# A change to a kernel

A Trainium2 kernel in Tile. Each change is traced through the code before it is run; then its result is given, and at the end why.

## The inputs

From the reference program:

~~~python
D_MODEL = 1024
BATCH = 1
SEQ = 1024
DEPTH = 2
EPS = 1e-6
ROPE_THETA = 10000.0
MASK_VALUE = -1e30
DN_HEADS = 4
DN_DK = 128
DN_DV = 128
DN_CONV = 4
DN_CHUNK = 64
SC_CHANNELS = 512
SC_CONV = 3
HG_HEADS = 4
HG_DK = 128
HG_DV = 128
HG_CHUNK = 64
SWA_PATTERNS = ((128, 1), (512, 4), (2048, 16))
SWA_HEADS = 4
SWA_DH = 128
FFN_HIDDEN = -(-8 * D_MODEL // (3 * 256)) * 256
DN_W = DN_HEADS * DN_DK
DN_VW = DN_HEADS * DN_DV
AB_SPLITS = (2 * DN_W + DN_VW, DN_VW, DN_HEADS, DN_HEADS, SC_CHANNELS, SC_CHANNELS, SC_CHANNELS)
AB_IN = sum(AB_SPLITS)
AB_OUT = DN_VW + SC_CHANNELS
HG_W = HG_HEADS * HG_DK
HG_VW = HG_HEADS * HG_DV
SWA_W = len(SWA_PATTERNS) * SWA_HEADS * SWA_DH
CD_SPLITS = (HG_W, HG_W, HG_VW, HG_VW, SWA_W, SWA_W, SWA_W)
CD_IN = sum(CD_SPLITS)
CD_OUT = HG_VW + SWA_HEADS * SWA_DH
N_EVEN = (DEPTH + 1) // 2
N_ODD = DEPTH // 2
kernel_name = 'hybrid_deltanet_shortconv_hgrn2_dilated_swa'
_drawn_inputs = setup_inputs
def setup_inputs(seed: int = 0) -> dict:
    key = jax.random.key(seed)
    keys = iter(jax.random.split(key, 24))
    f32 = jnp.float32
    def dense(shape, fan_in):
        return jax.random.normal(next(keys), shape, f32) * (fan_in ** -0.5)
    def gain(shape):
        return 1.0 + 0.02 * jax.random.normal(next(keys), shape, f32)
    x = jax.random.normal(next(keys), (BATCH, SEQ, D_MODEL), f32)
    norm_mix_g = gain((DEPTH, D_MODEL))
    norm_ffn_g = gain((DEPTH, D_MODEL))
    norm_final_g = gain((D_MODEL,))
    ab_w_in = dense((N_EVEN, D_MODEL, AB_IN), D_MODEL)
    dn_conv_w = dense((N_EVEN, DN_CONV, 2 * DN_W + DN_VW), DN_CONV)
    dn_a_log = jnp.log(jax.random.uniform(next(keys), (N_EVEN, DN_HEADS), f32, 1.0, 16.0))
    dt = jnp.exp(jax.random.uniform(next(keys), (N_EVEN, DN_HEADS), f32, math.log(1e-3), math.log(1e-1)))
    dn_dt_bias = dt + jnp.log(-jnp.expm1(-dt))
    dn_norm_g = gain((N_EVEN, DN_DV))
    sc_conv_w = dense((N_EVEN, SC_CONV, SC_CHANNELS), SC_CONV)
    ab_w_out = dense((N_EVEN, AB_OUT, D_MODEL), AB_OUT)
    cd_w_in = dense((N_ODD, D_MODEL, CD_IN), D_MODEL)
    hg_lower_bounds = 0.1 * jax.random.normal(next(keys), (N_ODD, HG_W), f32)
    hg_norm_g = gain((N_ODD, HG_DV))
    cd_w_out = dense((N_ODD, CD_OUT, D_MODEL), CD_OUT)
    ffn_w_gate = dense((DEPTH, D_MODEL, FFN_HIDDEN), D_MODEL)
    ffn_w_up = dense((DEPTH, D_MODEL, FFN_HIDDEN), D_MODEL)
    ffn_w_down = dense((DEPTH, FFN_HIDDEN, D_MODEL), FFN_HIDDEN)
    return {'x': x, 'norm_mix_g': norm_mix_g, 'norm_ffn_g': norm_ffn_g, 'norm_final_g': norm_final_g,
            'ab_w_in': ab_w_in, 'dn_conv_w': dn_conv_w, 'dn_a_log': dn_a_log, 'dn_dt_bias': dn_dt_bias,
            'dn_norm_g': dn_norm_g, 'sc_conv_w': sc_conv_w, 'ab_w_out': ab_w_out,
            'cd_w_in': cd_w_in, 'hg_lower_bounds': hg_lower_bounds, 'hg_norm_g': hg_norm_g,
            'cd_w_out': cd_w_out, 'ffn_w_gate': ffn_w_gate, 'ffn_w_up': ffn_w_up, 'ffn_w_down': ffn_w_down}
def setup_inputs(seed=0):
    import zlib
    import numpy as np
    out = dict(_drawn_inputs(seed))
    spreads = {}
    factors = {'norm_ffn_g': 3.262, 'norm_final_g': 2.998, 'dn_norm_g': 7.178, 'hg_norm_g': 8.0}
    for name, (base, spread) in spreads.items():
        noise = np.random.default_rng([zlib.crc32(name.encode()), seed]).standard_normal(out[name].shape)
        drawn = base * np.exp(spread * noise) if base else spread * noise
        out[name] = jnp.asarray(drawn.astype(out[name].dtype))
    for name, factor in factors.items():
        out[name] = (out[name] * factor).astype(out[name].dtype)
    return out
~~~

## The kernel

This version passes the check below. Parts that the changes do not touch are left out, as marked.

~~~python
from contextlib import ExitStack
import numpy as np
import concourse.bass as bass
import concourse.tile as tile
from concourse import mybir
from concourse._compat import with_exitstack
F32 = mybir.dt.float32
F32R = mybir.dt.float32r
I32 = mybir.dt.int32
AF = mybir.ActivationFunctionType
ALU = mybir.AluOpType
PSUM = bass.MemoryType.PSUM
DRAM = bass.MemoryType.DRAM
MULT, ADD, SUB, MAX, MIN = ALU.mult, ALU.add, ALU.subtract, ALU.max, ALU.min
# ... lines 15 to 40 left out
def hybrid_trunk_kernel(ctx: ExitStack, tc: tile.TileContext, x_t, w_all, w_down, w_ba, vecs, c_f, c_i, c_rope, out):
    nc = tc.nc
    V, S, G, T = nc.vector, nc.scalar, nc.gpsimd, nc.tensor
# ... lines 44 to 67 left out
    onec = const.tile([P, 8], F32, name="onec")
    V.memset(onec, 1.0)
# ... lines 70 to 108 left out
    class Trunk:
# ... lines 110 to 126 left out
        def piece(self, half, d, eng=None, cols=ALL, n=None):
# ... lines 128 to 139 left out
            else:
                (eng or G).tensor_tensor(a, a, q, op=ADD)
        def rms(self, half, cols=ALL, between=lambda: None):
# ... lines 143 to 155 left out
            G.tensor_tensor(r, v, mhalf[:, 0:n], op=ALU.pow)
# ... lines 157 to 188 left out
    class Up:
        early = False
        def __init__(self, layer, left):
# ... lines 192 to 197 left out
            self.x, self.y, self.z, self.u2, self.g1, self.c22 = {}, {}, {}, {}, {}, {}
# ... lines 199 to 225 left out
        def sums(self, a, b):
            s = self.left.tile([P, DM], F32, tag="s", name="ws", bufs=1)
            G.tensor_tensor(s[:, HT:], b[:, :HT], b[:, HT:], op=ADD)
            G.tensor_tensor(s[:, :HT], s[:, HT:], a[:, :HT], op=SUB)
            return s
        def sums_late(self, a, b, s):
            G.tensor_tensor(b[:, :HT], a[:, :HT], b[:, :HT], op=SUB)
            G.tensor_tensor(a[:, HT:], a[:, HT:], s[:, :HT], op=SUB)
# ... lines 234 to 251 left out
        def snap(self, f):
            g = self.g1[f] = self.gate()
# ... lines 254 to 257 left out
        def gate11(self, f):
            S.activation(self.g1[f], self.g1[f], AF.Silu)
# ... lines 260 to 276 left out
        def add22(self, f):
            c = self.c22[f] = self.kept(f >= 3, "c22")
# ... lines 279 to 282 left out
        def end21(self, f, t4):
# ... lines 284 to 286 left out
            V.tensor_tensor(h, self.g1.pop(f), x, op=MULT)
            dma(self.hid[0, f], h)
            self.tiles[f] = [h]
        def end12(self, f, b22):
# ... lines 291 to 296 left out
            G.tensor_tensor(h, h, self.c22.pop(f), op=MULT)
# ... lines 298 to 468 left out
        def turn(self, tr, row, b11, b21, hx, close, left, right):
# ... lines 470 to 491 left out
            sub(G, u0[:, :HT], g0[:, :HT], u0[:, :HT])
            sub(G, g0[:, HT:], g0[:, HT:], s[:, :HT])
# ... lines 494 to 513 left out
                    if c is lo:
                        between()
            def high(t, src, cs=(lo, hi)):
                for c in cs:
                    S.copy(t[0][:, c, :], src[:, c, :])
            def rest(t, src):
                for c in (lo, hi):
                    sub(V, t[1][:, c, :], src[:, c, :], t[0][:, c, :].bitcast(F32))
            tr.scale(1, row, pb, (0,))
            g = [self.snap(0)]
            low = self.prepared(0, u0, "s3", "a22")
            s = self.left.tile([P, DM], F32, tag="s", name="ws", bufs=1)
            sub(G, s[:, HT:], ga[:, HT:], sa[:, :HT])
            tr.scale(1, row, pb, (1, 2, 3))
            self.upper(a1)
            comb(t1, a0, a1, a0)
            low()
            u1 = self.raw("u", 1)
            tr.scale(1, row, pb, range(KH, KT))
            low = self.prepared(0, g0, None, "s4")
            low()
            u2 = self.raw("u", 2)
            sub(G, u1[:, :HT], ga[:, :HT], u1[:, :HT])
            rest(t1, a0)
            self.p5(0, t1, psm())
            self.p5(1, t1, psm())
            g.append(self.snap(1))
            comb(t2, a0, b1, a0)
            rest(t2, a0)
            self.add11(0, g[0])
            g.append(self.snap(2))
            high(b22, b1)
            V.tensor_tensor(sa[:, HT:], u2[:, :HT], u2[:, HT:], op=ADD)
            sub(V, sa[:, :HT], sa[:, HT:], w2[:, :HT])
            low = self.prepared(2, sa, "s2", "s1")
            sub(G, w2[:, HT:], w2[:, HT:], sa[:, :HT])
            sub(G, u2[:, :HT], w2[:, :HT], u2[:, :HT])
            self.p6(0, t2)
            comb(t3, a1, b1, a1, low)
            self.p6(1, t2)
            rest(t3, a1)
            self.p5(2, t1, psg())
            low = self.prepared(1, u1, "s3", "a22")
            comb(t4, b0, b0, a0, low)
            self.p6(2, t2)
            rest(t4, b0)
            rest(b22, b1)
            close()
            self.right = right("up")
            self.ends((ga, sa, s), u2, w2, g, t3, t4, b22)
            return b22, t3, t4
        def upper(self, b12):
            pass
        def ends(self, one, u2, w2, g, t3, t4, b22):
            s1 = one[2]
            us = [self.take()]
            self.first = [self.hidden()]
            self.p7(0, t3)
            self.add22(0)
            us.append(self.take())
            self.right.tile([P, 32], F32, name="pad")
            self.p7(1, t3)
            self.add22(1)
            self.add11(1, g[1])
            self.gate11(0)
            self.gate11(1)
            low = self.prepared(1, s1, None, "s4", us[0])
            low()
            low = self.prepared(2, u2, "s3", "a22", us[1])
            low()
            self.add11(2, g[2])
            self.part(2, w2, None, "s4")
            a, b = self.raw("g", 3), self.raw("u", 3)
            low = self.prepared(3, a, "a11", "a12")
            self.end(0, t4, b22)
            low()
            s = self.sums(a, b)
            self.w3 = a, b, s
            self.gate11(2)
            self.end(1, t4, b22)
# ... lines 594 to 601 stand in the diff
            self.qk = {f[1:]: dr.tile([2, P, 2, HT], F32, name=f"qk{i}") for i, f in enumerate(self.HEADS) if f[0] == "k"}
            self.bkq = {(h, half): dr.tile([3, P, HT], F32, name=f"bkq{h}{half}") for h in range(4) for half in range(2)}
            self.b12 = dr.tile([P, KH, HT], F32, name="b12")
            self.units = {f: {} for f in range(n)}
            self.x, self.y, self.z, self.u2, self.g1, self.c22 = {}, {}, {}, {}, {}, {}
            self.snaps = self.right = None
        def src(self, kind, f):
            f = self.HEADS[f]
            if f[0] == "k":
                return w_all[W_AT["cd", (16 if kind == "g" else 28) + f[1] * 4 + f[2]]]
            return w_all[W_AT["cd", (4 if kind == "g" else 0) + f[1]]]
        def upper(self, b12):
            dma(self.b12, b12)
        def bounds(self, hp):
            self.lb, self.omlb = hp.tile([P, 4], F32, name="lb"), hp.tile([P, 4], F32, name="omlb")
            es2 = hp.tile([P, 8], F32, name="lbe")
            e, s2 = es2[:, 0:4], es2[:, 4:8]
            raw = vec[:, R_LB:R_LB + 4]
            V.tensor_tensor(e, raw, raw, op=SUB)
            S.activation(e, e, AF.Exp)
            V.reciprocal(s2, e)
            V.tensor_tensor(e, e, s2, op=MULT)
            V.tensor_tensor(self.lb, e, e, op=SUB)
            V.tensor_scalar(self.omlb, self.lb, -1.0, 1.0, op0=MULT, op1=ADD)
        def turned(self):
            return self.right.tile([P, HT], F32, tag="r", name="r", bufs=2)
        def done(self, f, i, half, c, psum=False):
            kind = self.HEADS[f]
            if kind[0] == "k":
                return self.roped(self.qk[kind[1:]][i, :, half], kind[1], half, c, psum)
            if i == 0:
                return self.forget(self.bkq[kind[1], half], kind[1], c)
            return self.query(self.bkq[kind[1], half], c, psum)
        def roped(self, dst, p, half, c, psum):
            t = slice(half * HT, (half + 1) * HT)
            r = self.turned()
            S.copy(r[0:64], c[64:128])
            S.copy(r[64:128], c[0:64])
            G.tensor_tensor(r, r, self.rope[:, 1, t], op=MULT)
            V.tensor_tensor(c, c, self.rope[:, 0, t], op=MULT)
            yield
            if p == 0:
                d = r if psum else c
                V.tensor_tensor(d, c, r, op=ADD)
            else:
                n = (None, 4, 16)[p]
                d = self.scratch("d")
                V.tensor_tensor(d.rearrange("p (r i) -> p i r", r=n), c.rearrange("p (i r) -> p i r", r=n),
                                r.rearrange("p (i r) -> p i r", r=n), op=ADD)
            dma(dst, d)
            yield
        def forget(self, dst, h, c):
            r = self.turned()
            G.tensor_scalar(c, c, -44.0, None, op0=MAX)
            S.activation(r, c, AF.Exp, scale=-1.0)
            G.tensor_scalar(c, r, 1.0, None, op0=ADD)
            yield
            V.reciprocal(c, c)
            d = self.scratch("d")
            G.tensor_tensor(d, r, c, op=MULT)
            yield
            S.activation(r, c, AF.Ln, scale=self.omlb[:, h:h + 1], bias=self.lb[:, h:h + 1])
            S.activation(d, d, AF.Copy, scale=self.omlb[:, h:h + 1])
            dma(dst[1], d)
            yield
            for j in range(4):
                t = slice(j * P, (j + 1) * P)
                V.tensor_tensor_scan(c[:, t], onec[:, 0:1].to_broadcast([P, P]), r[:, t], 0.0, op0=MULT, op1=ADD)
            dma(dst[0], c)
            yield
        def query(self, dst, c, psum):
            r = self.turned()
            S.activation(r, c, AF.Tanh, scale=0.5)
            yield
            d = r if psum else c
            V.scalar_tensor_tensor(d, r, 1.0, c, op0=ADD, op1=MULT)
            dma(dst[2], d)
            yield
        def add22(self, f):
            c = self.c22[f] = self.kept(f >= 2, "c22")
            S.copy(c, self.x[f])
            V.tensor_tensor(c, c, self.z[f], op=ADD)
        def row2(self, f, t4):
            x = self.x.pop(f)
            self.prod(x, f, "a22", t4, first=False)
            return self.done(f, 1, 0, x, True)
        def row1(self, f, b22):
            z = self.z.pop(f)
            self.prod(z, f, "s4", b22, first=False)
            del self.units[f]
            h = self.u2.pop(f)
            V.tensor_tensor(h, h, z, op=ADD)
            return self.done(f, 0, 1, h)
        def ends(self, one, u2, w2, g, t3, t4, b22):
            us = [self.take()]
            self.rope = self.right.tile([P, 2, T_LEN], F32, name="rope")
            dma(self.rope, c_rope)
            us.append(self.take())
            self.right.tile([P, 32], F32, name="pad")
            self.p7(0, t3)
            self.add22(0)
            self.p7(1, t3)
            self.add22(1)
            self.add11(1, g[1])
            low = self.prepared(1, one[2], None, "s4", us[0])
            low()
            g0 = self.done(0, 0, 0, self.g1.pop(0))
            next(g0)
            low = self.prepared(2, u2, "s3", "a22", us[1])
            low()
            self.add11(2, g[2])
            next(g0)
            self.part(2, w2, None, "s4")
            a, b = self.raw("g", 3), self.raw("u", 3)
            low = self.prepared(3, a, "a11", "a12")
            g1 = self.done(1, 0, 0, self.g1.pop(1))
            next(g1)
            x0 = self.row2(0, t4)
            low()
            next(g1)
            next(x0)
            s = self.sums(a, b)
            self.w3 = a, b, s
            z0 = self.row1(0, b22)
            next(x0)
            next(z0)
            c0 = self.done(0, 1, 1, self.c22.pop(0))
            x1 = self.row2(1, t4)
            next(z0)
            next(c0)
            next(x1)
# ... lines 733 to 739 stand in the diff
                b22, t3, t4 = self.turn(tr, row, b11, b21, hx, close, left, right)
            t1, t2 = self.t12
            n, self.tail = len(self.HEADS), iter(())
            with tc.manual_schedule(engines={E.PE, E.DVE, E.Activation, E.Pool, E.SP}):
                self.p7(2, t3)
                for f in range(3, n):
                    self.pair(f, n, b11, b21, b22, t1, t2, t3, t4)
            return [[b11, b21], [t1, b22]]
        def pair(self, f, count, b11, b21, b22, t1, t2, t3, t4):
            n = f + 1
            more = n < count
            self.p1(f, b11)
            self.add22(f - 1)
            c = self.done(f - 1, 1, 1, self.c22.pop(f - 1))
            if f == 3:
                a, b, s = self.w3
                self.sums_late(a, b, s)
                self.part_b(3, s)
            else:
                self.part_d(f, self.a)
            if more:
                an = self.raw("g", n, n % 3 == 1) if f == 3 else self.next
                if f > 3:
                    bn = self.raw("u", n, n % 3 == 2)
            else:
                low = [self.left.tile([P, DM], F32, tag=t, name="raw", bufs=1) for t in ("spare", "s")]
                for i, raw in enumerate(low):
                    dma(raw.rearrange("p (k t) -> p k t", k=2), self.b12[:, 2 * i:2 * i + 2])
                raws = [ring.tile([P, DM], F32, tag="raw", name="raw", bufs=2) for _ in range(2)]
                for i, raw in enumerate(raws):
                    dma(raw, w_all[W_AT["cd", 8 + i]])
            next(c)
            self.p2(f, b21, psm())
            g = self.snap(f)
            next(self.tail, None)
            if f == 3:
                bn = self.raw("u", n)
                self.part_c(3, b)
                self.part_d(3, a)
            next(c)
            self.add11(f, g)
            next(self.tail, None)
            if more:
                s = self.sums(an, bn)
            g = self.done(f, 0, 0, self.g1.pop(f))
            next(g)
            x = self.row2(f - 1, t4)
            next(x)
            if more:
                self.part_a(n, an)
            z = self.row1(f - 1, b22)
            next(x)
            next(g)
            if more:
                self.sums_late(an, bn, s)
            self.p6(f, t2)
            next(z)
# ... lines 797 to 813 stand in the diff
                return
            next(z)
            for i, raw in enumerate(low):
                raw = raw.rearrange("p (k t) -> p k t", k=2)
                split(t1[0][:, 2 * i:2 * i + 2], t1[1][:, 2 * i:2 * i + 2], raw)
            self.p7(f, t3)
            self.add22(f)
            c = self.done(f, 1, 1, self.c22.pop(f))
            next(c)
            x = self.row2(f, t4)
            next(x)
            next(c)
            z = self.row1(f, b22)
            next(x)
            next(z)
            self.first = []
            for raw in raws:
                self.first.append(unit())
                split(self.first[-1][:, 0, :], self.first[-1][:, 1, :], raw)
            next(z)
            next(z, None)
    def down(layer, up, tr, hx, hr, src, step, after):
        NK = NF // 2
        places = iter("hhxxxx" "hhhhxx" "hhxxxx" "hhhhxx" "hhxxxx" "xxhhhh")
        x = [up.bank, psm(), psm(), psm()]
        z = [psg(), psg(), psu(), psu()]
        def weights(src, n):
            w = unit()
            raw = ring.tile([P, DM], F32, tag="raw", name="raw", bufs=2)
            dma(raw[:, 0:n], src)
            split(w[:, 0, 0:n], w[:, 1, 0:n], raw[:, 0:n])
            return w
        def operand(src, i):
            n = min(2, NK - 2 * i)
            p, b = (hx, 6) if next(places) == "x" else (hnp, 8)
            q = p.tile([P, KH, HT], F32R, tag="hn", name="hidq", bufs=b)
            raw = hr.tile([P, 2, HT], F32, tag="hr", name="hr", bufs=2)
            dma(raw[:, 0:n], src[2 * i:2 * i + n].rearrange("f p t -> p f t"))
            split(q[:, 0:n, :], q[:, 2:2 + n, :], raw[:, 0:n])
            return q
        def add(half, d, o, cols=ALL, done=True):
            h = tr.at(half, d)[:, cols]
            with tc.high_priority(offset=100):
                V.tensor_tensor(h, h, o[:, cols], op=ADD)
            if done:
                after(half, d, cols)
        def last(part, d):
            a, b = slice(0, HT // 2), slice(HT // 2, HT)
            with tc.manual_schedule(engines={mybir.EngineType.PE}):
                oa, ob = psu(), psm()
                part(oa, range(NK), a)
                add(1, d, oa, a)
                part(ob, range(3), b)
                r = tr.rms(1, a)
                part(ob, range(3, 7), b)
                scaled(1, a, tr.spread(r))
                part(ob, range(7, NK), b)
                add(1, d, ob, b)
                scaled(1, b, tr.spread(tr.rms(1, b)))
        def s1_done(q):
            if layer == 1 and q == 3:
                add(1, q, z[q], done=False)
        def s3_done(q):
            add(1, q + 4, x[q], done=False)
            add(1, q + 4, z[q])
        wd, sd = w_down[layer], up.sums_d
        b1, b2 = slice(0, NK), slice(NK, NF)
        products = (
            (wd[0, 0], up.hid[0, b1], x, True, lambda q: add(0, q, x[q], done=False)),
            (wd[0, 1], up.hid[0, b2], z, True, lambda q: add(0, q, z[q])),
            (sd[3], up.ts[0], z, True, s1_done),
            (sd[0], up.ts[1], x, False, lambda q: add(1, q, x[q], done=False)),
            (sd[2], up.ts[2], x, False, s3_done),
            (wd[1, 1], up.ts[3], x, False, lambda q: add(0, q + 4, x[q])),
            (sd[1], up.hid[1, b2], z, False, lambda q: add(1, q, z[q])))
        ops = {0: up.lead}
        for n, (w_src, _, banks, new, then) in enumerate(products):
            ops[n + 1] = []
            ws = {} if n else dict(enumerate(up.lead_w))
            def at(t):
                if t // 8 not in ws:
                    m = min(DM, ND - t // 8 * DM)
                    ws[t // 8] = weights(w_src[:, t // 8 * DM:t // 8 * DM + m], m)
                return ws[t // 8], slice(t % 8 * P, (t % 8 + 1) * P)
            for q in range(4):
                def part(o, ks, cols=ALL, first=new):
                    for k in ks:
                        w, c = at(q * NK + k)
                        b = ops[n][k // 2]
                        mm3(o[:, cols], [(w[:, 0, c], w[:, 1, c], b[:, k % 2, cols], b[:, 2 + k % 2, cols])],
                            first and k == 0, k == NK - 1, skip_group_check=True)
                        t = q * NK + k
                        if t % 7 == 3 and t < 42 and n + 1 < len(products):
# ... lines 907 to 937 left out
    def mixer_ab(hn, rb, hp, tr, first, second, close):
# ... lines 939 to 952 left out
        def lead(o, half, carry=None):
            xp = fp.tile([P, 3 + HT], F32, tag="xp", name="xp", bufs=3)
            if half == 0:
                G.memset(xp[:, 0:3], 0.0)
            else:
                G.tensor_copy(xp[:, 0:3], carry)
# ... lines 959 to 978 left out
        with ExitStack() as es:
# ... lines 980 to 983 left out
            sc_names = ("beta", "g", "gc", "gl", "c1", "c2", "cu", "gt", "rk", "rq", "bk")
# ... lines 985 to 990 left out
            def scalars():
                with ExitStack() as e2:
# ... lines 993 to 1008 left out
                    V.tensor_scalar(t1, ba[:, :, 0:4], -80.0, None, op0=MAX)
# ... lines 1010 to 1013 left out
                    V.tensor_scalar(t2, t1, 0.0, None, op0=MAX)
# ... lines 1015 to 1029 left out
                    g2 = sca["g"].rearrange("p c h -> p (c h)")
                    T.matmul(o[:, 0:32], tri, g2, start=True, stop=True)
                    T.matmul(o[:, 32:64], ones, g2, start=True, stop=True)
# ... lines 1033 to 1044 left out
                    V.tensor_scalar(sca["c1"], sca["beta"], 0.5, None, op0=MULT)
# ... lines 1046 to 1057 left out
            def short_conv(tick):
# ... lines 1059 to 1063 left out
                for hh in range(2):
                    wb = wload(("abg", 2 * hh), ("abg", 2 * hh + 1))
                    for i in range(2):
# ... lines 1067 to 1069 left out
                        G.memset(cs[:, 0:2], 0.0)
# ... lines 1071 to 1094 left out
            if True:
# ... lines 1096 to 1098 left out
                def conv_silu(h, which, w, half, carry, d):
# ... lines 1100 to 1102 left out
                    if half == 0:
                        G.tensor_copy(carry[:, which, :], xp[:, HT:])
# ... lines 1105 to 1116 left out
                def chunk_mats(h, half, kk, v):
# ... lines 1118 to 1133 left out
                    G.tensor_tensor(r8, n8, mhalf[:, 0:8], op=ALU.pow)
# ... lines 1135 to 1200 left out
            def inverses():
# ... lines 1202 to 1216 left out
                with ExitStack() as e2:
# ... lines 1218 to 1231 left out
                    G.memset(y, 0.0)
                    G.memset(y.rearrange("p a b -> p (a b)")[:, 0:1024:33], 1.0)
# ... lines 1234 to 1246 left out
                    for i in range(2):
                        yts.append(xp_.tile([P, 4, P], F32, name=f"yt{i}"))
                        G.memset(yts[i], 0.0)
                        x64s.append(xp_.tile([64, 4, 64], F32, name=f"x64{i}"))
                        G.memset(x64s[i], 0.0)
# ... lines 1252 to 1255 left out
            def delta(yd, xd, load_al, load_cx):
# ... lines 1257 to 1264 left out
                def level1(c, lv):
# ... lines 1266 to 1271 left out
                    z1 = z1s[c] = bt("z1", [4, 32])
                    for r in (0, 64):
                        V.tensor_copy(z1[r:r + 32], lv[r:r + 32, 0:P].rearrange("p (h t) -> p h t", h=4))
                    for b in range(4):
                        G.tensor_copy(yt[b * 32:(b + 1) * 32, :, b * 32:(b + 1) * 32],
                                      yd[b * 32:(b + 1) * 32, e0:e0 + 4, :])
                    for b in range(2):
                        G.tensor_copy(x64[b * 32:(b + 1) * 32, :, b * 32:(b + 1) * 32],
                                      xd[b * 32:(b + 1) * 32, e0:e0 + 4, :])
                def level2(c, lv):
                    yt, x64, z1 = yts[c % 2], x64s[c % 2], z1s.pop(c)
                    for h in range(4):
                        for r in (0, 64):
                            T.matmul(lv[r:r + 32, 256 + h * 32:256 + (h + 1) * 32], xd[r:r + 32, c * 4 + h, :],
                                     z1[r:r + 32, h, :], start=True, stop=True)
# ... lines 1287 to 1302 left out
                def level4(c, lv):
# ... lines 1304 to 1313 left out
                    V.tensor_tensor(ys[c], yt, hb(sca["c1"][:, c, :]), op=MULT)
# ... lines 1315 to 1362 left out
                def gated(c):
# ... lines 1364 to 1370 left out
                    G.tensor_tensor(rr, ss, mhalf[:, 0:4], op=ALU.pow)
# ... lines 1372 to 1422 left out
    def mixer_cd(hn, hp, pairs):
# ... lines 1424 to 1428 left out
        with ExitStack() as es:
# ... lines 1430 to 1447 left out
            G.memset(attn, 0.0)
# ... lines 1449 to 1463 left out
            def hgrn(h, half, states):
                b, kk, q = raws.pop(2 * h + half)
                def decayed(bs):
# ... lines 1467 to 1478 left out
                    else:
                        S.activation(mb[:, :, 1, :], mb[:, :, 1, :], AF.Exp)
                        G.tensor_copy(mb[:, :, 0, :], kb[:, :, 0, :])
# ... lines 1482 to 1521 left out
                for r in range(4):
                    z = slice(r * 32, (r + 1) * 32)
                    G.tensor_copy(attn[z, :, z], ac[z])
# ... lines 1525 to 1581 left out
                G.tensor_tensor(rr, ss, mhalf[:, 0:4], op=ALU.pow)
# ... lines 1583 to 1646 left out
            class Attend:
# ... lines 1648 to 1674 left out
                def scores(self, n):
# ... lines 1676 to 1681 left out
                    for j, jj, m, z in self.blocks(n):
# ... lines 1683 to 1685 left out
                        S.activation(s[:, z], s[:, z], AF.Exp, scale=-1.0, bias=nm, accum_out=self.st[:, j, 1:2])
                def short_scores(self, n):
# ... lines 1688 to 1696 left out
                    for x in range(2):
# ... lines 1698 to 1700 left out
                        S.activation(s[:, z], s[:, z], AF.Exp, scale=-1.0, bias=nm,
# ... lines 1702 to 1845 left out
            for i in range(2):
                diag.append(tl(f"dp{i}", (256,)))
                G.memset(diag[i], 0.0)
# ... lines 1849 to 1872 left out
        S.activation(hi, x, AF.Copy, scale=g)
        V.scalar_tensor_tensor(lo, x, g, hi.bitcast(F32), op0=MULT, op1=SUB)
# ... lines 1875 to 1928 left out
        S.activation(h, h, AF.Copy, scale=vec[:, R_FIN + d:R_FIN + d + 1])
# ... lines 1930 to 2055 left out
~~~

## The check

Each version is built for the chip and then run in the instruction-level simulator with its race detector on. The run must end, and the outputs must be finite and agree with the reference within bounds. A version can fail by a data race, a semaphore race, a deadlock, NaN or inf, wrong values, a read of memory that it has not written, or a refusal by the build. The simulator fills memory that was never written with NaN and refuses most reads of bytes that still belong to an earlier tile. Tile gives a tile its slot at its first write; tiles of one tag take their slots in the order in which the code first writes them, while other ready work may be reordered; a deadlock over slots is found when the kernel is built. The race detector takes semaphore waits and drains, with what follows from them, as order. Queue order serves between TensorE's matmuls and transposes, except in the row-tile case below; on another engine it does not order a compute instruction's write after an earlier compute instruction's read, whatever the distance. It also counts as data races, when nothing orders them, two engines on one PSUM bank and 32-partition quadrant, reads included; two matmuls from different row tiles of one tiling mode into one bank and quadrant; and two Pool instructions in which different Q7 cores both read or both write the same 16 partitions, the cores being counted from each operand's start partition. A wait on an engine's compute instruction covers its earlier compute instructions. Most reads of SBUF or PSUM bytes last written under another tensor's name are refused, padding included.

## Change 1, to the kernel above

~~~diff
--- before.py
+++ after.py
@@ -594,8 +594,8 @@
             self.block_load()
     class Pairs(Up):
         early = True
-        HEADS = (("k", 0, 0), ("k", 0, 1), ("k", 0, 2), ("k", 0, 3), ("f", 0), ("k", 1, 0), ("k", 1, 1), ("f", 1),
-                 ("k", 1, 2), ("k", 1, 3), ("f", 2), ("k", 2, 0), ("k", 2, 1), ("f", 3), ("k", 2, 2), ("k", 2, 3))
+        HEADS = (("k", 0, 0), ("k", 0, 1), ("k", 0, 2), ("k", 0, 3), ("k", 1, 0), ("k", 1, 1), ("f", 0), ("k", 1, 2),
+                 ("k", 1, 3), ("f", 1), ("k", 2, 0), ("k", 2, 1), ("f", 2), ("k", 2, 2), ("f", 3), ("k", 2, 3))
         def __init__(self, left):
             self.left, self.n = left, 0
             n = len(self.HEADS)
@@ -733,7 +733,7 @@
             z1 = self.row1(1, b22)
             next(c0)
             next(x1)
-            self.spill = (z1, self.done(1, 1, 1, self.c22.pop(1)), self.done(2, 0, 0, self.g1.pop(2)))
+            self.spill = (self.done(1, 1, 1, self.c22.pop(1)), z1, self.done(2, 0, 0, self.g1.pop(2)))
         def run(self, tr, row, b11, b21, hx, close, left, right):
             E = mybir.EngineType
             with tc.manual_schedule(engines={E.PE, E.DVE, E.Activation, E.Pool}):
@@ -797,17 +797,16 @@
             self.p5(f, t1, psg())
             if more:
                 self.part_b(n, s)
-                if f == 3:
-                    z1, c1, g2 = self.spill
-                    for x in (z1, z, c1, z1, g2, c1):
-                        next(x)
-                    z = g2
                 next(g, None)
                 if n + 1 < count:
                     self.next = self.raw("g", n + 1, (n + 1) % 3 == 1)
                 self.part_c(n, bn)
                 next(z)
                 next(g, None)
+                if f in (3, 4, 5):
+                    x = self.spill[f - 3]
+                    next(x)
+                    next(x)
                 self.tail = z
                 self.a = an
                 self.p7(f, t3)
~~~

### Trace

1. The diff, hunk by hunk.
- Hunk 1 reorders `HEADS`. The "f" heads move from indices 4, 7, 10, 13 to 6, 9, 12, 14. It touches `src`, `done`, the DRAM tiles `self.qk` and `self.bkq`, and the use of tags "r" (`bufs=2`) and `scratch("d")`.
- Hunk 2 swaps the first two entries of `self.spill`: now (c1, z1, g2).
- Hunk 3 removes the block that ran the spill in `pair(3)` and the line `z = g2`. It adds two `next(x)` on `self.spill[f - 3]` for f = 3, 4, 5. It touches tag "r", the tiles `c22[1]`, `u2[1]`, `g1[2]`, and `self.tail`.

2. Hunk 1, indexing. `src` picks weights by `f[0]`, `f[1]`, `f[2]`. `done` stores to `self.qk[kind[1:]]` or `self.bkq[kind[1], half]`. Both are keyed by the head tuple, not the position. Only the name `qk{i}` follows the index. All twelve "k" tuples and four "f" tuples are still present once each. Indices 0 to 3 and 15 are unchanged. No two "f" heads are adjacent: 12 and 14 have ("k", 2, 2) between them.

3. Step counts of the generators. `roped` has 2 yields, `query` 2, `forget` 4. All three call `self.turned()` in their first step, and the first write of `r` falls in that step. The last read of `r` is in step 2 for `roped` and `query`. In `forget` it is in step 4, the scan. In `pair(f)`: `c` = (f-1, 1, 1), `x` = (f-1, 1, 0), `g` = (f, 0, 0), `z` = (f-1, 0, 1). For an "f" head, `g` and `z` are `forget`.

4. Does every generator finish, without a bare `next` past its end?
- `c`: two `next(c)`. `x`: two `next(x)`.
- `g`: two bare calls, then two `next(g, None)`, so 4 steps are available.
- `z`: one call after `p6`, one after `part_c`, then two `next(self.tail, None)` in the following trip.
- At f = 3 the old code advanced `z` inside the removed block and rebound it to `g2`. Now `next(z)` after `part_c` is step 2 of head 2, a `roped`, which completes it.
- Spill entries belong to heads 1, 1 and 2, all "k". Each gets exactly 2 calls. In `ends`, `z1 = self.row1(1, b22)` is only created; no `next(z1)` is printed there.
- Last trip, f = 15: `z` is head 14, ("f", 3), a `forget` with 4 steps. `more` is false. The printed calls are `next(z)` after `p6` and `next(z)` after the `return`. Then `z = self.row1(f, b22)` rebinds the name. `self.tail = z` stands inside `if more:` and is skipped. Head 14 half 1 therefore gets 2 of its 4 steps.

5. What the missing steps hold. Step 3 of `forget` ends in `dma(dst[1], d)` and step 4 in `dma(dst[0], c)`. Here `dst` is `self.bkq[3, 1]`. Plane 2 is written by `query` through `c` in the same trip, with both steps run. Planes 0 and 1 of `bkq31` have no writer. In the old order head 14 was ("k", 2, 2), whose 2 steps fit the two calls, and the last "f" head was 13, whose `z` ran in trip 14 and finished through `self.tail` in trip 15.

6. Who reads them? `hgrn` unpacks `b, kk, q = raws.pop(2 * h + half)`, three items matching the three planes. The load that fills `raws` is left out. `bkq` has shape [3, P, HT] per (h, half), and h = 3, half = 1 is one of the eight keys, so `b` and `kk` for that key come from DRAM that nothing wrote. This is certain on every schedule once the run reaches it.

7. Does the build stop earlier on tag "r"? Two slots, first writes in code order. Trip with an "f" head, f = 6:
- `c` writes r1 and releases it at its step 2.
- The tail is a finished `roped`.
- `g` step 1 takes r2, held until step 4. `x` step 1 takes r3, last read at `next(x)` after `row1`.
- `z` step 1 takes r4, after r3's last read. Live: r2, r4.
- `g` steps 3 and 4 release r2, `z` step 2 releases r4.
At most two are live.

8. Trip 7, where `z` is `forget`. `g` and `x` overlap as two tiles, and both finish before `z` step 1. `z` holds one slot into trip 8. There `c` takes the other, and the order is c1, tail 3, c2, tail 4. Both slots are free before `g` starts. The pair of trips 12 to 14 follows the same pattern: in trip 14 the tail of head 12 ends before `g` of head 14 starts.

9. Spill and tag "r". In trips 3, 4, 5 heads 2 to 5 are "k". At the new position `g` finished at its second call and `z` finished one line above. The spill entry runs both steps back to back with both slots free. The move of ("f", 0) to index 6 keeps a `forget` out of these trips.

10. Trip 15 and the abandoned `r`. Its accessors are the Exp, `G.tensor_scalar(c, r, 1.0, ...)` and `G.tensor_tensor(d, r, c, op=MULT)`. A tile is released after all its traced accessors, so the slot returns after step 2. The scratch `d` has one write and no reader, and is released likewise. The later `c`, `x`, `z` of head 15 run c1, x1, c2, z1, x2, two live at most. No slot cycle arises here.

11. Longer lifetimes. `c22[1]` is now consumed late in trip 3, `u2[1]` in trip 4, `g1[2]` in trip 5, where all three were consumed in trip 3 before. Could a later tile of the same tag need the slot before the release is issued under `manual_schedule`? `snap(f)` allocates `g1[3]`, `g1[4]`, `g1[5]` through `self.gate()` while `g1[2]` is live. `g1[3]` is done in trip 3 and `g1[4]` in trip 4, so two are live at a time. In the old order `snap(3)` also preceded `g2`, giving two. `add22` uses `self.kept(f >= 2, "c22")`, so head 1 takes the other branch from heads 2 onward. The bodies of `gate`, `kept`, `add11` and the place where `u2` is allocated are left out, so this question stays open.

12. Legality and order. No new instruction form or operand appears; apart from the two steps that head 14 half 1 misses (step 4), the same generator steps are issued at other points. Each stays on pool tiles whose dependencies Tile tracks. For p = 0 the spill entries write `d = c` in place with `psum` false and use no scratch tile.

13. Weighing. The fault from steps 4 to 6 follows from printed lines and holds on every schedule: `bkq[3, 1]` planes 0 and 1 are never stored and are later consumed by `hgrn`. A slot deadlock from step 11 would come first, at build, but it is only possible and rests on unseen lines. Never-written memory holds NaN, so the fault could surface as NaN downstream; the first event is the load of unwritten DRAM itself. The forecast is a failure by a read of memory never written, with NaN as the second most likely report.

Verdict before the run: it reads memory that it has not written, or goes out of bounds (chance of passing: 4 in 100).

### Result

The version produced NaN or inf.

~~~text
NonfiniteError: bkq31_9328 has 65536 nan elements, 100%
~~~

## Trying a fix

Steps 4 to 6 found it: `bkq31` is `self.bkq[3, 1]`, and 65536 is P * HT, 128 * 512, one plane of its three. The last trip must finish `z` before `row1(f, b22)` rebinds it; draining there keeps the new `HEADS` whole.

~~~diff
--- before.py
+++ after.py
@@ -813,4 +813,6 @@
                 return
             next(z)
+            next(z, None)
+            next(z, None)
             for i, raw in enumerate(low):
                 raw = raw.rearrange("p (k t) -> p k t", k=2)
~~~

Head 14 now gets all four `forget` steps, so planes 1 and 0 of `bkq[3, 1]` are stored. The other "f" heads finish through `self.tail`. The added steps follow step 2 directly, before head 15 takes any further "r" tile, so `z` holds one slot and nothing allocates between. The remaining risk is a fault that the NaN hid, such as a race or a slot conflict near the closing trip; the failing version was built, which makes a slot deadlock less likely. Chance of passing: 88 in 100.

The patched version passed the check.

The run confirms that planes 0 and 1 of `bkq[3, 1]` are now stored in time, with no race or slot fault; the patched version was not run on a chip. The patch cures the fault and keeps the whole change. The original kernel gives the `z` of its head 14 no more calls than its `roped` needs, and no other printed place needs mending.

## Why change 1 failed

The rule comes from the code: a generator's stores are issued only if it is advanced past them. Each trip must therefore give a generator as many `next` calls as it has steps with work, or hand it on to a trip that does. Before the change, index 14 was `("k", 2, 2)`, a `roped`, which the last trip's two calls complete, and the last `forget` was handed on through `self.tail`.

A chip would be harmed too (not run): `hgrn` would likely take stale DRAM as `b` and `kk`.

The trace in hindsight. Step 4 decided it: "Head 14 half 1 therefore gets 2 of its 4 steps." Step 5 named the unwritten planes. Step 10 is false in one detail: after `z = self.row1(f, b22)` the code calls `next(x)` before `next(z)`, so head 15 runs c1, x1, c2, x2, z1, not c1, x1, c2, z1, x2. Its count of two live tiles at most still holds. Step 9 is false in a detail too: `next(z)` stands two lines above the spill, with `next(g, None)` between them. For these heads that call does no work, so both slots are free as it says.

Step 13 ranked NaN second as the form of the report; the never-written DRAM of its forecast was reported as NaN. Step 6 rested on the left-out load that fills `raws`, and the message fits such a read. Step 11 rested on the left-out `gate` and `kept`. The failing version was built and ran, which settles that slot doubt and agrees with the tag "r" counts of steps 7 to 10. The patched version keeps the change's spill order and passed.

To carry over. When a change reorders items that are driven by hand-placed `next` calls, count each generator's yields against the calls it receives in every trip. Check the last trip above all, where a hand-over such as `self.tail = z` is skipped and the name is rebound.
